# A change to a kernel

A Trainium2 kernel in raw Bass. Each change is traced through the code before it is run; then its result is given, and at the end why.

## The inputs

From the reference program:

~~~python
D_MODEL = 1024
BATCH = 1
SEQ = 512
DEPTH = 1
CHUNK = 64
EPS = 1e-6
MLA_HEADS = 8
MLA_Q_RANK = 384
MLA_KV_RANK = 256
MLA_NOPE = 64
MLA_ROPE = 32
MLA_V = 64
MLA_QK = MLA_NOPE + MLA_ROPE
ROPE_THETA = 10000.0
Q_BLOCK = 128
RWKV_HEADS = 8
RWKV_HEAD = 64
RWKV_DIM = RWKV_HEADS * RWKV_HEAD
W_LORA = 64
A_LORA = 64
G_LORA = 128
LN_X_EPS = 64e-5
MIX_WIDTH = MLA_HEADS * MLA_V + RWKV_DIM
MLA_COLS = MLA_Q_RANK + MLA_KV_RANK + MLA_ROPE
RWKV_COLS = 3 * RWKV_DIM + W_LORA + A_LORA + G_LORA
IN_COLS = MLA_COLS + RWKV_COLS
MLA_SPLITS = (MLA_Q_RANK, MLA_Q_RANK + MLA_KV_RANK)
RWKV_SPLITS = (RWKV_DIM, 2 * RWKV_DIM, 3 * RWKV_DIM, 3 * RWKV_DIM + W_LORA, 3 * RWKV_DIM + W_LORA + A_LORA)
PEER_HEADS = 8
N_KEYS = 128
N_EXPERTS = N_KEYS * N_KEYS
PEER_DQ = 256
PEER_DHALF = PEER_DQ // 2
PEER_TOPK = 16
TOK_BLOCK = 128
CONV_CH = D_MODEL // 2
CONV_K = 31
CONV_GROUPS = 8
POOL_CH = D_MODEL // 2
POOL_WINDOWS = (2, 4, 8, 16)
N_POOL_GROUPS = len(POOL_WINDOWS)
FFN_K = 3
def setup_inputs(seed=0):
    out = dict(first_inputs(seed))
    for name, value in second_inputs(seed + 1).items():
        if name != "x":
            out[name + "_2"] = value
    return out
def setup_inputs(seed=0):
    import zlib
    import numpy as np
    out = dict(_drawn_inputs(seed))
    spreads = {}
    factors = {'g_cq': 2.83,
     'g_qnorm': 2.874,
     'g_knorm': 3.053,
     'g_attn_out': 9.706,
     'w2': 2.963,
     'a0': 2.846,
     'ln_x_w': 14.013,
     'ln_x_b': 13.756,
     'g_ffn': 8.037,
     'b_ada_2': 8.0,
     'b_dw_a_2': 8.0,
     'ln_a_g_2': 200.0,
     'ln_a_b_2': 200.0,
     'pool_scale_2': 164.107,
     'ln1_b_2': 2.854,
     'b_dw_f_2': 27.502,
     'ln2_b_2': 2.831}
    for name, (base, spread) in spreads.items():
        noise = np.random.default_rng([zlib.crc32(name.encode()), seed]).standard_normal(out[name].shape)
        drawn = base * np.exp(spread * noise) if base else spread * noise
        out[name] = __import__('jax').numpy.asarray(drawn.astype(out[name].dtype))
    for name, factor in factors.items():
        out[name] = (out[name] * factor).astype(out[name].dtype)
    return out
~~~

## The kernel

This version passes the check below. Parts that the changes do not touch are left out, as marked.

~~~python
from contextlib import ExitStack
import numpy as np
import concourse.bass as bass
from concourse import mybir
ALU = mybir.AluOpType
ACT = mybir.ActivationFunctionType
F32 = mybir.dt.float32
I32 = mybir.dt.int32
U32 = mybir.dt.uint32
AX = mybir.AxisListType.X
P = 128
S = 512
NT = S // P
D = 1024
# ... lines 15 to 20 left out
DR = 32
HALF = DR // 2
QR = 384
KVR = 256
MLA_COLS = QR + KVR + DR
# ... lines 26 to 40 left out
    before = turn - (7 if turn < SEVEN + 7 else RING)
    return before if before >= 0 else None
def ring_uses(turn):
    before = ring_before(turn)
    return 1 if before is None else 1 + ring_uses(before)
# ... lines 46 to 56 left out
PSEL = NSEL // PARTS
# ... lines 58 to 78 left out
def conv_steps(t, k):
    if t < 3 or k < CONV_FROM:
        return range(0)
    return range(3 * (k - CONV_FROM) // 2, 3 * (k + 1 - CONV_FROM) // 2)
# ... lines 83 to 90 stand in the diff
    ("yT2", 2, 2), ("xT", 1, 1), ("pq", 16, 0), ("s", 4, 0), ("wo2", 8, 0), ("pq2", 16, 0), ("s2", 8, 0), ("acc", 46, 10), ("in2", 24, 4), ("ln", 0, 2), ("yb", 0, 8),
    ("pw", 0, 8), ("wout", 3, 13), ("up", 44, 0), ("down", 4, 4), ("end", 0, 0),
]
FIRST_A, FIRST_D = {}, {}
_a = _d = 0
# ... lines 96 to 102 stand in the diff
def unit_job(u):
    return FIRST_A["att"] + u + sum(pr_after(v) is not None for v in range(u))
def pr_job(m):
    if m < PR_EARLY:
        return FIRST_A["qkT"] + m
    return FIRST_A["att"] + 4 * (m - PR_EARLY) + 3 if m < PR_IN_ATT else FIRST_A["pr"] + m - PR_IN_ATT
def chain_a(c):
    return FIRST_A["chain"] + 3 * c + (0, 2, 4, 5)[c]
# ... lines 111 to 117 stand in the diff
FIRST_SCORE_AT = 11
def mix_steps(k):
    if k < MIX_FROM:
        return range(0)
# ... lines 122 to 173 left out
def build(nc, x, pos, cst, vec, row1, gffn, row2, w_in, w_uq, w_uk, w_uv, lora, w_o, w_pq, keys, uv,
          w_ada, w_in2, w_pw, w_pool, w_out, w_up, w_down, out):
    with ExitStack() as ctx:
        def sb(name, shape, dt=F32):
            return ctx.enter_context(nc.sbuf_tensor(name, shape, dt))
        X = sb("X", [P, NT, D])
        HN = sb("HN", [P, NT, D])
        HT = sb("HT", [P, KD, S])
        WR = sb("WR", [P, NWR, CH])
# ... lines 183 to 191 left out
        def vv(name, m=None):
            a, b = VEC[name]
            return V[:, a:b] if m is None else V[:, a + m:a + m + 1]
        def r1(name):
            return RW[:, ROW1[name][0]:ROW1[name][1]]
        def ar(a, n, *dims):
            v = AR[:, a:a + n]
            if len(dims) == 1:
                return v.rearrange("p (a b) -> p a b", a=dims[0])
            if len(dims) == 2:
                return v.rearrange("p (a b c) -> p a b c", a=dims[0], b=dims[1])
            return v
# ... lines 204 to 206 left out
        names = ["a_full", "a_free", "d_full", "d_free", "dve", "act",
                 "in_x", "in_const", "in_gffn", "in_row2", "out_done",
                 "xn", "xn2", "xn3", "xn4",
                 "cn", "qk_normed", "masked", "smax", "probs", "raw_used", "lora_in", "prt",
# ... lines 211 to 219 left out
        w_sem = [ctx.enter_context(nc.semaphore(f"w_slot{i}")) for i in range(NWR + 6)]
        uv_full = [ctx.enter_context(nc.semaphore(f"uv_full{i}")) for i in range(RING)]
        n = {nm: 0 for nm in names}
        def tell(ins, name):
            n[name] += 1
            ins.then_inc(s[name], 1)
        QK = ar(0, 6144).rearrange("p (t g d) -> p t g d", t=NT, g=2 * H)
        QKT = ar(6144, 8192, 2 * H)
        VA = ar(14336, 2048, NT)
        CT = ar(16384, 2560, 5)
        PM = ar(18944, 2688, NT)
        PB = ar(18944, 1024, 2)
        PT = ar(19968, 1024, 2)
        RT, KT, VT, LT = (ar(2048 * i, 2048, 4) for i in range(4))
        SG, CS, AT, KK, GT, E1, E2 = (ar(2048 * i, 2048, 4) for i in range(4, 11))
        RAW = ar(16384, 4 * 513, 4)
        RAWX = ar(20992, 3 * 513, 3)
# ... lines 237 to 240 left out
        MT, CTL, XI, ZI = VT, LT, E1, E2
        XP = HT[:, 4:8, :]
        XTS = WR[:, 0, :].rearrange("p (q c n) -> p q c n", q=4, n=P)
        UR64 = HN[0:64, :, 512:1024]
        BY_HALF = [0, 2, 4, 6, 1, 3, 5, 7]
        def XT(h):
            a = 512 * BY_HALF.index(h)
            return WR[:, 0, a:a + 512]
        MATS = [ar(4096, 3072).rearrange("p (m h n) -> p m h n", m=3, h=H),
                ar(18432, 3072).rearrange("p (m h n) -> p m h n", m=3, h=H)]
        FS = [ar(4096 + 3072, 1024, 2), ar(18432 + 3072, 1024, 2)]
        UV = AR[:, 0:RING * 2048].rearrange("p (r n) -> p r n", r=RING)
        QPT0 = ar(18432, 2048, 16)
        QPT = [ar(18432, 2048, 16), WR[:, 2, 2048:4096].rearrange("p (m n) -> p m n", m=16), ar(18432, 2048, 16)]
        ADAROW = [HN[:, i % 2 if i < 10 else 2, 512:1024] for i in range(12)]
        SS = [ar(20480, 2048), None, ar(20480, 2048), RW]
        def score(t, g):
            return HT[:, g // 2, P * (g % 2):P * (g % 2) + P] if t == 1 else SS[t][:, P * g:P * g + P]
        CAND = ar(16384, 2048)
        GF = C[:, CONST["lowrow"][0]:CONST["lowrow"][0] + D]
        ROWDIAG = CAND
        YAP1 = ar(16384, 4 * 414, 4)
        SGA1 = ar(18040, 1536, 4)
        CV1 = SGA1
        GA1 = ar(19576, 3072, 8)
        GB1 = HN[:, 0:3, :].rearrange("p t n -> p (t n)").rearrange("p (a b) -> p a b", a=8)
# ... lines 267 to 272 left out
        SGA = ar(0, 2048, 4)
        PO = ar(0, 2048, 4)
        YAP = ar(2048, 4 * 542, 4)
        UP = ar(4216, 4 * 528, 4)
        CV = ar(6328, 2048, 4)
        GA = ar(8376, 4096, 8)
        GB = ar(12472, 4096, 8)
        R2 = ar(16600, NROW2)
        MG = HT
        EQ = VT
        FT = ar(0, NF * S, NF)
        HT4 = ar(11264, 4096, 8)
        UR = HN.rearrange("p a b -> p (a b)")[:, 0:4 * 514].rearrange("p (a b) -> p a b", a=4)
        UC = HT[:, 0:4, :]
        sc_at = [0]
        def small(w, dt=F32):
# ... lines 289 to 292 left out
            return v if dt is F32 else v.bitcast(dt)
# ... lines 294 to 298 left out
        bon = small(32)
# ... lines 300 to 319 left out
        DOT = small(RING)
        GEL = small(RING)
        csil2 = small(8)
        STATE = [tmid, HN[:, NT - 1, 512:1024]]
        ffst = small(14 * NT)
        chunks = []
        HOME = [WR[:, i, :] for i in range(NWR)] + [ar(4096 * i, 4096) for i in range(3)] + [ar(14336, 2048), WR[:, 2, 2048:4096], WR[:, 2, 0:2048]]
        SLOTS = []
        def col_chunk(w, c0, w_cols, chan, job, k=KD):
            chunks.append((k * w_cols, w[:, c0:c0 + w_cols].rearrange("(k p) n -> p k n", p=P), k, chan, job))
        col_chunk(w_in, 0, 512, "a", FIRST_A["pm"] + 3)
        col_chunk(w_in, 512, 160, "d", FIRST_D["pm"] + 3)
        col_chunk(w_uq, 0, 768, "d", FIRST_D["q"] + 3, 3)
# ... lines 333 to 339 stand in the diff
            col_chunk(w_ada, 512 * i, 512, "a", chain_a(3) + 2 if i == 9 else ada_job(i))
        SLOTS += [i % 3 for i in range(12)]
        col_chunk(w_o, 0, 512, "a", FIRST_A["wo2"] + 2)
        col_chunk(w_o, 512, 512, "a", FIRST_A["s2"] + 7)
        SLOTS += [1, 2]
        for i in range(4):
            col_chunk(w_pq, 512 * i, 512, "a", FIRST_A["pq2"] + 3 if i == 2 else FIRST_A["pq"] + 15)
        chunks.append((2048, keys, 1, "a", FIRST_A["s"] + 3))
        col_chunk(w_pq, 512, 512, "a", FIRST_A["pq2"] + 7)
        chunks.append((2048, keys, 1, "a", FIRST_A["s2"] + 7))
        col_chunk(w_pq, 1536, 512, "a", FIRST_A["pq2"] + 11)
        col_chunk(w_pq, 0, 512, "a", FIRST_A["pq2"] + 15)
        SLOTS += [4, 5, 0, 3, 6, 1, 8, 0, 1]
        in2_order = [1, 0, 2, 3, 4, 5, 6]
        in2_last = [("a", 3), ("d", 3), ("a", 7), ("a", 11), ("a", 15), ("a", 19), ("a", 23)]
        for q, i in enumerate(in2_order):
            col_chunk(w_in2, 512 * i, 512, "a", half_job(4 * q + 3))
        for i, (ch, j) in zip(in2_order, in2_last):
            col_chunk(w_in2, 512 * i, 512, ch, (FIRST_A if ch == "a" else FIRST_D)["in2"] + j)
        chunks.append((1024, w_pool.rearrange("g p n -> p g n"), 4, "d", FIRST_D["yb"] + 7))
        chunks.append((4096, w_pw.rearrange("(k p) n -> p k n", p=P), 4, "d", FIRST_D["pw"] + 7))
        for i in range(2):
            col_chunk(w_out, 512 * i, 512, "d", FIRST_D["wout"] + 8 + i)
        for i in range(11):
            col_chunk(w_up, 512 * i, 512, "a", FIRST_A["up"] + 4 * i + 3)
        for i in range(6):
            k = min(4, NF - 4 * i)
            chunks.append((k * D, w_down[512 * i:512 * i + k * P, :].rearrange("(k p) n -> p k n", p=P), k, "down", i))
        SLOTS += [i % NWR for i in range(len(chunks) - len(SLOTS))]
        EARLIER = [[j for j in range(i) if SLOTS[j] == SLOTS[i]] for i in range(len(chunks))]
        s_down = ctx.enter_context(nc.semaphore("down_chunk"))
        CNUM = {}
        at = 0
        for nm, cnt in (("pm", 2), ("uq", 1), ("uk", 1), ("uv", 1), ("pr", 4), ("lora", 1), ("ada", 12),
                        ("wo", 2), ("pq", 4), ("keys", 1), ("pq1", 1), ("keys2", 1), ("pq3", 1), ("pq0", 1), ("in2a", 7), ("in2", 7), ("pool", 1), ("pw", 1), ("wout", 2), ("up", 11),
                        ("down", 6)):
            CNUM[nm] = at
            at += cnt
        assert at == len(chunks)
        def chunk(pe, number, k=None):
            cols, _, kk, _, _ = chunks[number]
            pe.wait_ge(w_sem[SLOTS[number]], 16 * (len(EARLIER[number]) + 1))
            return HOME[SLOTS[number]][:, 0:cols].rearrange("p (k n) -> p k n", k=k or kk)
        block = ctx.enter_context(nc.Block())
        @block.sync
        def _(sp):
            for t in range(NT):
                sp.dma_start(X[:, t, :], x[P * t:P * t + P, :]).then_inc(s["in_x"], 16)
            sp.dma_start(C[:, :], cst).then_inc(s["in_const"], 16)
            sp.dma_start(V[:, :], vec).then_inc(s["in_const"], 16)
            sp.dma_start(RW[:, 0:NROW1], row1).then_inc(s["in_const"], 16)
            sp.dma_start(posi[:, :], pos).then_inc(s["in_const"], 16)
            def load(i):
                cols, src, k, _, _ = chunks[i]
                if EARLIER[i]:
                    _, _, _, chan, job = chunks[EARLIER[i][-1]]
                    if chan == "down":
                        sp.wait_ge(s_down, job + 1)
                    else:
                        sp.wait_ge(s[chan + "_full"], job + 1)
                elif SLOTS[i] == 8:
                    sp.wait_ge(s["a_full"], FIRST_A["wo2"] + 4)
                elif SLOTS[i] == 7:
                    sp.wait_ge(s["a_full"], pr_job(3) + 1)
                elif SLOTS[i] in (3, 6):
                    sp.wait_ge(s["a_full"], chain_a(3) + 3)
                elif SLOTS[i] > 3:
                    sp.wait_ge(s["a_full"], chain_a(2) + 3)
                dst = HOME[SLOTS[i]][:, 0:cols]
                if len(src.shape) == 3:
                    dst = dst.rearrange("p (k n) -> p k n", k=k)
                sp.dma_start(dst, src).then_inc(w_sem[SLOTS[i]], 16)
            for i in range(len(chunks)):
                load(i)
                if i == CNUM["ada"] + 11:
                    sp.wait_ge(s["ct"], 4 * (LEVELS - 2))
                    sp.dma_start(GF, gffn).then_inc(s["in_gffn"], 16)
                if i == CNUM["wout"]:
                    sp.wait_ge(s["row2free"], 1)
                    sp.wait_ge(s["moved"], 4)
                    sp.wait_ge(s["pooled"], 4)
                    sp.dma_start(R2, row2).then_inc(s["in_row2"], 16)
            for t in range(NT):
                for half in range(2):
                    sp.wait_ge(s["fin"], 2 * t + half + 1)
                    sl = slice(512 * half, 512 * half + 512)
                    sp.dma_start(out[P * t:P * t + P, sl], X[:, t, sl]).then_inc(s["out_done"], 16)
            sp.wait_ge(s["out_done"], 32 * NT)
        @block.tensor
        def _(pe):
# ... lines 430 to 438 left out
            def transposes(chan, srcs, rows=P, cols=P):
                b = bank(chan)
                for i, src in enumerate(srcs):
                    ins = nc.tensor.transpose(b[0:cols, rows * i:rows * i + rows], src, ident[0:rows, 0:rows])
                full(chan, ins)
            def product(chan, pairs, w=512, rows=P):
                b = bank(chan)[0:rows, 0:w]
                for i, (lhsT, rhs) in enumerate(pairs):
                    ins = nc.tensor.matmul(b, lhsT, rhs, start=(i == 0), stop=(i == len(pairs) - 1))
                full(chan, ins)
            def turn_block(ready, t, chans):
                pe.wait_ge(s[ready], t + 1)
                for i in range(2):
                    transposes(chans[i], [HN[:, t, P * k:P * k + P] for k in range(4 * i, 4 * i + 4)])
            def turn(ready, count=1):
                for k in range(KD):
                    if k == 0:
                        pe.wait_ge(s[ready], NT * count)
                    transposes("ad"[k % 2], [HN[:, t, P * k:P * k + P] for t in range(NT)])
            pe.wait_ge(s["in_const"], 64)
            turn("xn")
            pe.wait_ge(s["a_free"], FIRST_A["pm"])
            pe.wait_ge(s["d_free"], FIRST_D["pm"])
            w0_, w1_ = chunk(pe, 0), chunk(pe, 1)
            for t in range(NT):
                product("d", [(HT[:, k, P * t:P * t + P], w1_[:, k, :]) for k in range(KD)], 160)
            for t in range(NT):
                product("a", [(HT[:, k, P * t:P * t + P], w0_[:, k, :]) for k in range(KD)])
# ... lines 467 to 471 left out
            uq = chunk(pe, CNUM["uq"])
            for t in range(NT):
                for half in range(2):
                    product("ad"[half], [(CT[:, k, P * t:P * t + P], uq[:, k, 384 * half:384 * half + 384])
                                         for k in range(3)], 384)
            uk, uvw = chunk(pe, CNUM["uk"]), chunk(pe, CNUM["uv"])
            for t in range(NT):
                product("a", [(CT[:, 3 + k, P * t:P * t + P], uk[:, k, :]) for k in range(2)])
                product("d", [(CT[:, 3 + k, P * t:P * t + P], uvw[:, k, :]) for k in range(2)])
            def projection(m):
                w = chunk(pe, CNUM["pr"] + m // 4)
                product("a", [(w[:, k, P * (m % 4):P * (m % 4) + P], HT[:, k, :]) for k in range(KD)])
            for m in range(PR_EARLY):
                projection(m)
            pe.wait_ge(s["qk_normed"], NT)
            for g in range(2 * H):
                transposes("ad"[g % 2], [QK[:, t, g, :] for t in range(NT)], P, DQK)
            pe.wait_ge(s["a_free"], FIRST_A["att"])
            pe.wait_ge(s["d_free"], FIRST_D["att"])
            pe.wait_ge(s["masked"], 2 * H)
            units = [(t, h) for t in range(NT) for h in range(H)]
            for u in range(len(units) + 2):
# ... lines 494 to 503 left out
                if u >= 2:
                    t, h = units[u - 2]
                    pe.wait_ge(s["d_free"], FIRST_D["att"] + (1 if u == 2 else 2 * (u - 2)))
                    product("d", [(PT[:, (u - 2) % 2, P * j:P * j + P], VA[:, j, 64 * h:64 * h + 64])
                                  for j in range(t + 1)], 64)
                if pr_after(u) is not None:
                    projection(pr_after(u))
            for m in range(PR_IN_ATT, 14):
                projection(m)
            def modulation_rows(i):
                w = chunk(pe, CNUM["ada"] + i)
# ... lines 515 to 526 left out
                full("a", ins)
            def modulation(first, last):
                for i in range(first, last):
                    modulation_rows(i)
# ... lines 531 to 537 stand in the diff
            for m in range(4):
                product("a", [(lw[0:64, P * m:P * m + P], LT[0:64, 2, :])])
            for m in range(4):
                product("a", [(lw[64:128, P * m:P * m + P], LT[64:128, 0, :])])
            pe.wait_ge(s["kx_sq"], 4)
            b = bank("d")
            for t in range(NT):
                for m in range(4):
                    o = 8 * t + 2 * m
                    ins = nc.tensor.matmul(b[:, o:o + 2], E1[:, m, P * t:P * t + P], cc("head2"),
                                           start=True, stop=True)
# ... lines 549 to 555 stand in the diff
                for t in range(NT):
                    o = 8 * t + 2 * m
                    for e in (0, 1):
                        ins = nc.tensor.matmul(b[64 * e:64 * e + 64, P * t:P * t + P],
# ... lines 560 to 566 stand in the diff
                for m in range(4):
                    o = 8 * t + 2 * m
# ... lines 569 to 574 stand in the diff
            modulation_columns(9)
            pe.wait_ge(s["rhat"], 2)
            fa, fz, fd = FIRST_A["inv"], FIRST_A["invz"], FIRST_D["invz"]
            pe.wait_ge(s["a_free"], fa)
# ... lines 579 to 643 left out
            for c in range(NT):
# ... lines 645 to 662 left out
                else:
                    pe.wait_ge(s["a_free"], fa)
                    pe.wait_ge(s["d_free"], FIRST_D["wo0"])
                    for half in range(2):
                        wo = chunk(pe, CNUM["wo"] + half)
                        product("d", [(y0(k), wo[:, k, :]) for k in range(KD)])
# ... lines 669 to 674 left out
                if c + 1 < NT:
                    b = bank("d")
                    for pr in range(4):
                        for i, (lhsT, rhs) in enumerate(((KTOK[:, c, :], VTOK[:, c, :]), (BTOK[:, c, :], sk_))):
                            for o in (0, 64):
                                hv = slice(P * pr + o, P * pr + o + 64)
                                ins = nc.tensor.matmul(b[o:o + 64, 64 * pr:64 * pr + 64], lhsT[:, hv], rhs[:, hv],
# ... lines 682 to 859 left out
            for i in range(1, 11):
                w = chunk(pe, CNUM["up"] + i)
                for m in range(4):
                    product("a", [(w[:, k, P * m:P * m + P], HT4[:, k, :]) for k in range(KD)])
# ... lines 864 to 871 left out
            for i in range(3):
                w = chunk(pe, CNUM["down"] + i)
# ... lines 874 to 881 left out
            for t in range(NT):
                for half in (1, 0):
                    for i in range(3, 6):
                        if t == 0 and half == 1:
                            w[i - 3] = chunk(pe, CNUM["down"] + i)
                        for kk in range(w[i - 3].shape[1]):
                            down(w[i - 3], i, kk, t, half)
        @block.scalar
        def _(act):
            A = nc.scalar.activation
            def take():
                j = n["a_free"]
                act.wait_ge(s["a_full"], j + 1)
                return PA[:, j % 4, :]
            def link():
                act.wait_ge(s["act"], n["act"])
            def turned(dst, scale=None, bias=None):
                for k in range(0, KD, 2):
                    tell(A(dst[:, k, :], take(), ACT.Identity, scale=scale(k) if scale else 1.0,
                           bias=bias(k) if bias else 0.0), "a_free")
            def turned_block(dst, t, k0, scale=None, bias=None):
                b = take()
                if scale is None:
                    tell(nc.scalar.copy(dst[:, k0:k0 + 4, P * t:P * t + P],
                                        b.rearrange("p (k n) -> p k n", k=4)), "a_free")
                    return
                for i in range(4):
                    k = k0 + i
                    tell(A(dst[:, k, P * t:P * t + P], b[:, P * i:P * i + P], ACT.Identity, scale=scale(k),
# ... lines 911 to 945 left out
            for m in range(NT, PR_EARLY):
# ... lines 947 to 950 left out
            for t in range(NT):
                for h in range(H):
# ... lines 953 to 955 left out
                    if u >= 2:
                        act.wait_ge(s["d_full"], FIRST_D["att"] + (1 if u == 2 else 2 * u - 4))
# ... lines 958 to 961 left out
                    if pr_after(u) is not None:
                        raw(pr_after(u))
                    u += 1
            for m in range(PR_IN_ATT, 14):
                raw(m)
            def modulation(first, last):
                for i in range(first, last):
                    tell(nc.scalar.copy(ADAROW[i], take()), "a_free")
                    if 0 < i < 10:
                        modulation_columns(i - 1)
            def modulation_columns(i):
                tell(nc.scalar.copy(modr[:, 4 * i:4 * i + 4], take()[:, 0:4]), "a_free")
            modulation(0, 1)
# ... lines 975 to 980 stand in the diff
                tell(A(AT[:, m, :], take(), ACT.Sigmoid, bias=vv("a0", m)), "a_free")
# ... lines 982 to 989 stand in the diff
            act.wait_ge(s["d_full"], FIRST_D["tok"])
            tell(A(E2[:, :, :], CS[:, :, :], ACT.Exp, scale=KAPPA), "rexp")
            act.wait_ge(s["Lm"], 3)
# ... lines 993 to 995 left out
            modulation(5, 10)
# ... lines 997 to 1013 left out
            for c in range(NT):
# ... lines 1015 to 1018 left out
                for i, dst in enumerate((FS[c % 2][:, 0, :], FS[c % 2][:, 1, :], HN[:, c, 512:1024])):
# ... lines 1020 to 1023 left out
                    tell(nc.scalar.copy(dst, take()), "a_free")
                if c < 2:
                    modulation(10 + c, 11 + c)
# ... lines 1027 to 1056 left out
            def mix_copy(b):
                tell(nc.scalar.copy(HN[:, 2 + b // 2, 512 * (b % 2):512 * (b % 2) + 512], take()), "a_free")
# ... lines 1059 to 1066 left out
            def half_copy(b):
                q, m = divmod(b, 4)
                dst = (SGA1[:, m, :], YAP1[:, m, 30:414], UP1[m // 2][:, m % 2, :], GA1[:, m, :], GA1[:, 4 + m, :],
                       GB1[:, m, :], GB1[:, 4 + m, :])[q]
                tell(nc.scalar.copy(dst, take()[:, 0:3 * P]), "a_free")
# ... lines 1072 to 1074 left out
            def sum_back(t):
                for half in range(2):
                    tell(nc.scalar.copy(HN[:, t, 512 * half:512 * half + 512], take()), "a_free")
# ... lines 1078 to 1178 left out
        def _(dve):
            tt, ts, stt = nc.vector.tensor_tensor, nc.vector.tensor_scalar, nc.vector.scalar_tensor_tensor
            ttr = nc.vector.tensor_tensor_reduce
            def take():
                j = n["d_free"]
                dve.wait_ge(s["d_full"], j + 1)
                return PD[:, j % 4, :]
# ... lines 1186 to 1189 left out
            def rstd(dst, scale, eps):
# ... lines 1191 to 1195 left out
                link(nc.vector.reciprocal(r_, dst))
                link(tt(v_, v_, r_, ALU.mult))
                link(stt(v_, v_, -0.5, r_, ALU.mult, ALU.mult))
                link(stt(dst, v_, 1.5, r_, ALU.add, ALU.mult))
            def turned_block(dst, t, scale=None, bias=None):
                b = take()
                if scale is None:
                    tell(nc.vector.tensor_copy(dst[:, 4:8, P * t:P * t + P],
                                               b.rearrange("p (k n) -> p k n", k=4)), "d_free")
                    return
                for k in range(4, 8):
                    tell(ts(dst[:, k, P * t:P * t + P], b[:, P * (k - 4):P * (k - 4) + P], scale(k), bias(k),
                            ALU.mult, ALU.add), "d_free" if k == 7 else "dve")
            def turned(dst, scale=None, bias=None):
                for k in range(1, KD, 2):
                    b = take()
                    if bias:
                        tell(ts(dst[:, k, :], b, scale(k), bias(k), ALU.mult, ALU.add), "d_free")
                    elif scale:
                        tell(ts(dst[:, k, :], b, scale(k), None, ALU.mult), "d_free")
                    else:
                        tell(nc.vector.tensor_copy(dst[:, k, :], b), "d_free")
            def rms_rows(ready):
                for t in range(NT):
                    link(ttr(HN[:, t, :], X[:, t, :], X[:, t, :], 1.0, 0.0, ALU.mult, ALU.add, st_a[:, t:t + 1]))
                rstd(st_a[:, 0:NT], 1.0 / D, EPS)
                for t in range(NT):
                    tell(ts(HN[:, t, :], X[:, t, :], st_a[:, t:t + 1], None, ALU.mult), ready)
            def rms_row(ready, t, gain):
                link(ttr(HN[:, t, :], X[:, t, :], X[:, t, :], 1.0, 0.0, ALU.mult, ALU.add, st_a[:, t:t + 1]))
                rstd(st_a[:, t:t + 1], 1.0 / D, EPS)
                tell(stt(HN[:, t, :], X[:, t, :], st_a[:, t:t + 1], gain, ALU.mult, ALU.mult), ready)
# ... lines 1228 to 1252 left out
                tell(nc.vector.tensor_copy(PM[:, t, 512:672], take()[:, 0:160]), "d_free")
            dve.wait_ge(s["d_free"], n["d_free"])
            TMP = HN[:, 0:2, :].rearrange("p a b -> p (a b)")
            dve.wait_ge(s["a_full"], FIRST_A["pm"])
            dve.wait_ge(s["d_full"], FIRST_D["pm"])
            for t in range(NT):
                st = st_a[:, 8 + 2 * t:10 + 2 * t]
                dve.wait_ge(s["a_free"], FIRST_A["pm"] + t + 1)
# ... lines 1261 to 1266 left out
            for t in range(NT):
                link(nc.vector.tensor_copy(QK[:, t, H:2 * H, DN:DQK],
                                           PM[:, t, QR + KVR:MLA_COLS].unsqueeze(1).broadcast_to([P, H, DR])))
# ... lines 1270 to 1276 left out
                tell(nc.vector.tensor_copy(VA[:, t, :], take()), "d_free")
            dve.wait_ge(s["d_free"], n["d_free"])
            dve.wait_ge(s["a_free"], FIRST_A["qkT"])
# ... lines 1280 to 1284 left out
            for t in range(NT):
# ... lines 1286 to 1302 left out
                link(tt(t2, ro[2], ro[3], ALU.add), "qk_normed")
                link()
            for g in range(1, 2 * H, 2):
                tell(nc.vector.tensor_copy(QKT[0:DQK, g, :], take()[0:DQK, :]), "d_free")
            def mix(m):
                dst = (RT, KT, VT, LT)[m // 4][:, m % 4, :]
                dve.wait_ge(s["a_free"], pr_job(m) + 1)
                raw = raw_rows(m)
# ... lines 1311 to 1318 stand in the diff
                    t, h = units[u]
                    nk = P * (t + 1)
                    dve.wait_ge(s["a_full"], unit_job(u) + 1)
# ... lines 1322 to 1327 stand in the diff
                    if u >= 3:
                        dve.wait_ge(s["d_full"], FIRST_D["att"] + 2 * (u - 3) + 3)
                    tell(nc.vector.tensor_copy(PT[:, (u - 1) % 2, 0:P * (t + 1)], b[:, 0:P * (t + 1)]), "d_free")
                if u >= 2:
                    t, h = units[u - 2]
                    b = take()
# ... lines 1334 to 1343 stand in the diff
            for m in range(4):
                link(ts(KK[:, m, :], KT[:, m, :], vv("k_k", m), None, ALU.mult))
                tell(tt(E1[:, m, :], KK[:, m, :], KK[:, m, :], ALU.mult), "kx_sq")
            b = take()
            link(ts(rsum, b[:, 0:32], 1e-24, None, ALU.max), "d_free")
            tell(dve.nop(), "var")
            dve.wait_ge(s["a_free"], FIRST_A["lora"] + 8)
# ... lines 1351 to 1357 left out
                link(tt(KT[:, m, :], KT[:, m, :], E2[:, m, :], ALU.mult))
                link(stt(E1[:, m, :], RT[:, m, :], vv("r_k", m), KT[:, m, :], ALU.mult, ALU.mult))
            tell(dve.nop(), "rkk")
# ... lines 1361 to 1373 stand in the diff
            mid, end = cs4[:, :, :, 63:64].squeeze(3), cs4[:, :, :, 127:128].squeeze(3)
            md = st_a[:, 44:60].rearrange("p (m c) -> p m c", m=4)
            link(nc.vector.tensor_copy(md, mid))
# ... lines 1377 to 1386 left out
                tell(nc.vector.tensor_copy(VTOK[:, t, :], take()), "d_free")
# ... lines 1388 to 1398 left out
            def attention_squares(t):
                o3 = heads_of(HN[:, t, 0:512])
# ... lines 1401 to 1414 left out
            def attention_scale(t):
                o3 = heads_of(HN[:, t, 0:512])
                at = 32 * (t // 2) + 8 * (t % 2)
                link(tt(o3, o3, cosb[:, at:at + 8].unsqueeze(2).broadcast_to([P, H, 64]), ALU.mult))
                link(tt(HN[:, t, 0:512], HN[:, t, 0:512], r1("g_attn"), ALU.mult))
# ... lines 1420 to 1436 left out
            dve.wait_ge(s["a_full"], ada_job(9) + 1)
# ... lines 1438 to 1448 left out
                tell(nc.vector.tensor_copy(BTOK[:, t, :], take()), "d_free")
            for lev in range(1, LEVELS - 1):
                top = lev == LEVELS - 2
                for q in range(4):
# ... lines 1453 to 1462 left out
                    else:
# ... lines 1464 to 1467 left out
                        dve.wait_ge(s["a_full"], fz + 4 * (lev - 1) + q + 1)
# ... lines 1469 to 1472 left out
                tell(nc.vector.tensor_copy(XTS[0:64, q, :, 64:128], blocks(b[0:64, :])), "d_free")
# ... lines 1474 to 1479 left out
            def output_norm(t):
# ... lines 1481 to 1483 left out
                y = HN[:, t, 512:1024]
# ... lines 1485 to 1509 left out
            for c in range(NT):
                if c + 1 < NT:
                    matrices(c + 1)
                if c + 1 < NT:
# ... lines 1514 to 1516 left out
                    if c > 0:
                        dve.wait_ge(s["a_full"], chain_a(c - 1) + 3)
# ... lines 1519 to 1535 left out
                    tell(nc.vector.tensor_copy(y0_half(1), b.rearrange("p (a b n) -> p a b n", a=2, b=2)), "d_free")
# ... lines 1537 to 1546 left out
            tell(nc.vector.tensor_copy(HT[:, 4:8, 0:P], take().rearrange("p (k n) -> p k n", k=4)), "d_free")
# ... lines 1548 to 1613 left out
            def select_part(part, step):
                h0 = HEADS * part
                cols = slice(PSEL * part, PSEL * part + PSEL)
# ... lines 1617 to 1619 left out
                acc_ = [score(0, 0)[:, cols], score(0, 1)[:, cols]]
                eq = CAND.rearrange("p (k a) -> p k a", k=NSEL)[:, cols, :]
# ... lines 1622 to 1632 left out
                elif step == 11:
                    g3 = GATE[:, 0, cols].rearrange("p (h k) -> p h k", h=HEADS)
                    p3 = tpv[:, cols].rearrange("p (h k) -> p h k", h=HEADS)
# ... lines 1636 to 1638 left out
                    tell(ts(places[0], tpu[:, cols], 4, None, ALU.logical_shift_right), "dve")
                    tell(ts(places[1], tpu[:, cols], 15, None, ALU.bitwise_and), "dve")
                    dve.wait_ge(s["topk"], part + 1)
                elif step < 18:
                    q, i = divmod(step - 12, 3)
                    if i == 0:
                        link(nc.vector.tensor_copy(tpv[:, cols], places[q]))
                        tell(tt(eq, tpv[:, cols].unsqueeze(2).broadcast_to([P, PSEL, TOPK]),
# ... lines 1647 to 1654 left out
                else:
                    link(stt(acc_[0], acc_[0], float(NK), acc_[1], ALU.mult, ALU.add))
                    link(nc.vector.tensor_copy(IDX[:, 0, cols], acc_[0]), "idx")
# ... lines 1658 to 1663 left out
            def mixed(t, step):
                r_, w_, v_ = root[:, 0:1], root[:, 16:17], st_a[:, t:t + 1]
                link()
                if step == 0:
                    dve.wait_ge(s["a_free"], FIRST_A["wo2"] + 2 * (t - 1))
                    link(tt(X[:, t, :], X[:, t, :], HN[:, t, :], ALU.add))
                elif step == 1:
                    link(ttr(HN[:, t, :], X[:, t, :], X[:, t, :], 1.0, 0.0, ALU.mult, ALU.add, v_))
# ... lines 1672 to 1679 left out
                else:
                    tell(stt(HN[:, t, :], X[:, t, :], v_, GF, ALU.mult, ALU.mult), "xn2")
            def layer_rows(ready, t, src, dst, gain=None, shift=None):
                st = ffst[:, 14 * t:14 * t + 14]
                for i in range(2):
                    tell(nc.vector.bn_stats(st[:, 6 * i:6 * i + 6], src[:, 512 * i:512 * i + 512]), "dve")
# ... lines 1686 to 1688 left out
                if gain is None:
                    tell(ts(dst, src, st[:, 12:13], st[:, 13:14], ALU.subtract, ALU.mult), ready)
                else:
                    link(stt(dst, src, st[:, 12:13], gain, ALU.subtract, ALU.mult))
                    link(stt(dst, dst, st[:, 13:14], shift, ALU.mult, ALU.add), ready)
            def layer_step(step, t):
                st = ffst[:, 14 * t:14 * t + 14]
                src, v_ = X[:, t, :], st[:, 13:14]
                link()
                if step == 0:
                    for i in range(2):
                        tell(nc.vector.bn_stats(st[:, 6 * i:6 * i + 6], src[:, 512 * i:512 * i + 512]), "dve")
# ... lines 1701 to 1711 left out
                else:
                    tell(ts(HN[:, t, :], src, st[:, 12:13], v_, ALU.subtract, ALU.mult), "xn3")
            for step in range(PART_STEPS):
                select_part(0, step)
            projected(1)
            for t in (2, 3):
                turned_block(HT, t)
# ... lines 1719 to 1725 stand in the diff
                    link(ts(modc[:, o + 8:o + 16], modc[:, o + 8:o + 16], 1.0, None, ALU.add))
            def sum_out(t):
                for half in range(2):
                    b = take()
                    ins = nc.vector.tensor_copy(HN[:, t, 512 * half:512 * half + 512], b)
                    link(ins, "d_free")
                tell(dve.nop(), "sum_out")
            def added(t):
                dve.wait_ge(s["a_free"], back_job(t) + 2)
                link(tt(X[:, t, :], X[:, t, :], HN[:, t, :], ALU.add))
# ... lines 1736 to 1746 left out
            for t in range(NT):
                for k in range(NSEL):
# ... lines 1749 to 1786 left out
                    if ring_before(turn_) is not None:
                        dve.wait_ge(s["gelu"], ring_before(turn_) + 1)
                    ttr(UV[:, j, 0:D], UV[:, j, 0:D], HN[:, t, :], 1.0, 0.0, ALU.mult, ALU.add,
# ... lines 1790 to 1792 left out
            layer_rows("xn3", NT - 1, X[:, NT - 1, :], HN[:, NT - 1, :])
# ... lines 1794 to 1838 left out
            dve.wait_ge(s["a_full"], FIRST_A["in2"])
# ... lines 1840 to 1920 left out
        def _(pool):
# ... lines 1922 to 1928 left out
            for t in range(NT):
                pool.wait_ge(s["idx"], 1 if t == 0 else t + PARTS)
                for i in range(NSEL):
# ... lines 1932 to 1934 left out
                    if turn < 6:
                        pool.wait_ge(s["a_full"], FIRST_A["pq"] + 4 * (turn // 2) + 4)
                    if turn == SEVEN + 7:
                        pool.wait_ge(s["a_full"], FIRST_A["s"] + 4)
# ... lines 1939 to 1962 left out
            for m, w in enumerate(POOL):
                u = UP[:, m, :]
                src = u
# ... lines 1966 to 1968 left out
                while step < w:
                    dst = bufs_[i % 2]
# ... lines 1971 to 1973 left out
                    src = dst
# ... lines 1975 to 1980 left out
def kernel(**inputs):
# ... lines 1982 to 1987 left out
    def cols(v):
# ... lines 1989 to 2000 left out
    lora = _np.concatenate([_np.concatenate([f("w2")[0], f("a2")[0]], 0), f("g2")[0]], 1)
# ... lines 2002 to 2022 left out
~~~

## The check

Each version is built for the chip and then run in the instruction-level simulator with its race detector on. The run must end, and the outputs must be finite and agree with the reference within bounds. A version can fail by a data race, a semaphore race, a deadlock, NaN or inf, wrong values, a read of memory that it has not written, or a refusal by the build. The simulator fills memory that was never written with NaN and refuses most reads of bytes that still belong to an earlier tile.

## Change 1, to the kernel above

~~~diff
--- before.py
+++ after.py
@@ -83,8 +83,8 @@
 CH = 4096
 NWR = 3
 JOBS = [
-    ("hT", 4, 4), ("pm", 4, 4), ("cT", 3, 2), ("q", 4, 4), ("kv", 4, 4), ("qkT", 14, 8),
-    ("att", 38, 64), ("pr", 2, 0), ("ada0", 1, 0), ("lora", 12, 0), ("ada1", 19, 0), ("kn", 0, 5), ("bonus", 0, 1),
+    ("hT", 4, 4), ("pm", 4, 4), ("cT", 3, 2), ("q", 4, 4), ("kv", 4, 4), ("qkT", 15, 8),
+    ("att", 37, 64), ("pr", 2, 0), ("ada0", 3, 0), ("lora", 12, 0), ("ada1", 17, 0), ("kn", 0, 5), ("bonus", 0, 1),
     ("tok", 0, 4),
     ("inv", 8, 4), ("tok2", 4, 4), ("invz", 24, 44), ("chain", 17, 28),
     ("wo0", 0, 2), ("x0", 1, 1), ("pq0", 16, 0), ("s0", 4, 0), ("yT", 1, 1), ("wo", 0, 2),
@@ -96,7 +96,7 @@
 for _name, _na, _nd in JOBS:
     FIRST_A[_name], FIRST_D[_name] = _a, _d
     _a, _d = _a + _na, _d + _nd
-PR_EARLY, PR_IN_ATT = 6, 12
+PR_EARLY, PR_IN_ATT = 7, 12
 def pr_after(u):
     m = PR_EARLY + (u - 2) // 3
     return m if (u - 2) % 3 == 0 and PR_EARLY <= m < PR_IN_ATT else None
@@ -111,7 +111,7 @@
 def ada_job(i):
     if i >= 10:
         return chain_a(i - 10) + 3
-    return FIRST_A["ada1"] + 2 * (i - 1) if i > 0 else FIRST_A["ada0"]
+    return FIRST_A["ada1"] + 2 * (i - 2) if i > 1 else FIRST_A["ada0"] + i
 SCORE_AT = 117
 def last_steps(k):
     return range(min(4 * k, 4 * KD), min(4 * k + 4, 4 * KD))
@@ -333,7 +333,7 @@
         chunks.append((1024, w_uk.rearrange("(k p) n -> p k n", p=P), 2, "d", FIRST_D["kv"] + 3))
         chunks.append((1024, w_uv.rearrange("(k p) n -> p k n", p=P), 2, "d", FIRST_D["kv"] + 3))
         for i, w in enumerate((512, 512, 512, 256)):
-            col_chunk(w_in, MLA_COLS + 512 * i, w, "a", pr_job(4 * i + 3) if i < 3 else FIRST_A["lora"] + 11)
+            col_chunk(w_in, MLA_COLS + 512 * i, w, "a", pr_job(min(4 * i + 3, 13)))
         chunks.append((1024, lora, 1, "a", FIRST_A["lora"] + 11))
         SLOTS += [0, 1, 2, 0, 1, 2, 0, 1, 2, 7]
         for i in range(12):
@@ -531,7 +531,7 @@
                     if 0 < i < 10:
                         modulation_columns(i - 1)
             pe.wait_ge(s["csil"], 1)
-            modulation(0, 1)
+            modulation(0, 2)
             lw = chunk(pe, CNUM["lora"], 1)[:, 0, :]
             pe.wait_ge(s["lora_in"], 2)
             pe.wait_ge(s["prt"], 14)
@@ -549,7 +549,7 @@
             full("d", ins)
             for t in range(NT):
                 product("a", [(LT[:, 3, P * t:P * t + P], lw[:, 512:1024])])
-            modulation(1, 3)
+            modulation(2, 3)
             pe.wait_ge(s["kr"], 1)
             for m in range(4):
                 b = bank("d")
@@ -560,7 +560,6 @@
                                                rsum[:, o + e:o + e + 1].broadcast_to([P, 64]), ident,
                                                start=True, stop=True)
                 full("d", ins)
-            modulation(3, 5)
             pe.wait_ge(s["rkk"], 1)
             b = bank("d")
             for t in range(NT):
@@ -569,6 +568,7 @@
                     ins = nc.tensor.matmul(b[:, o:o + 2], E1[:, m, P * t:P * t + P], cc("head2"),
                                            start=True, stop=True)
             full("d", ins)
+            modulation(3, 5)
             for t in range(NT):
                 transposes("d", [VT[:, m, P * t:P * t + P] for m in range(4)])
             modulation(5, 10)
@@ -975,6 +975,7 @@
             act.wait_ge(s["prt"], 14)
             tell(A(LT[0:64, 2, :], LT[0:64, 0, :], ACT.Tanh), "lora_in")
             tell(A(LT[:, 3, :], LT[:, 1, :], ACT.Sigmoid), "lora_in")
+            modulation(1, 2)
             for m in range(4):
                 tell(A(SG[:, m, :], take(), ACT.Sigmoid, bias=vv("w0", m)), "a_free")
             for m in range(4):
@@ -982,8 +983,7 @@
             roots(rsum)
             for t in range(NT):
                 tell(nc.scalar.copy(GT[:, t, :], take()), "a_free")
-            modulation(1, 3)
-            modulation(3, 5)
+            modulation(2, 5)
             act.wait_ge(s["Lm"], 1)
             tell(A(fdec[:, :], fdec[:, :], ACT.Exp, scale=-KAPPA), "rexp")
             act.wait_ge(s["Lm"], 2)
@@ -1311,8 +1311,6 @@
                 link(tt(dst, raw[:, 0:512], raw[:, 1:513], ALU.subtract))
                 link(stt(dst, dst, vv("mu", m), raw[:, 1:513], ALU.mult, ALU.add), "raw_used")
                 tell(dve.nop(), "prt")
-            for m in range(2):
-                mix(m)
             units = [(t, h) for t in range(NT) for h in range(H)]
             for u in range(len(units) + 2):
                 if u < len(units):
@@ -1322,6 +1320,8 @@
                     b = PA[:, unit_job(u) % 4, 0:nk]
                     link(nc.vector.tensor_reduce(nmax[:, u:u + 1], b, AX, ALU.max))
                     tell(ts(nmax[:, u:u + 1], nmax[:, u:u + 1], -DQK ** -0.5, None, ALU.mult), "smax")
+                if u < PR_EARLY:
+                    mix(u)
                 if 1 <= u <= len(units):
                     t, h = units[u - 1]
                     b = take()
@@ -1334,10 +1334,8 @@
                     dve.wait_ge(s["a_free"], unit_job(u - 2) + 1)
                     link(nc.vector.reciprocal(st_a[:, 32:33], rsum[:, u - 2:u - 1]))
                     link(ts(HN[:, t, 64 * h:64 * h + 64], b[:, 0:64], st_a[:, 32:33], None, ALU.mult), "d_free")
-                if u + 2 < PR_EARLY:
-                    mix(u + 2)
-                if pr_after(u - 2) is not None:
-                    mix(pr_after(u - 2))
+                if pr_after(u - 5) is not None:
+                    mix(pr_after(u - 5))
             dve.wait_ge(s["d_free"], n["d_free"])
             for m in range(PR_IN_ATT, 14):
                 mix(m)
@@ -1361,13 +1359,13 @@
             for m in range(4):
                 b = take()
                 link(tt(KK[:, m, :], KK[:, m, :], b, ALU.mult), "d_free")
-            b = take()
-            tell(nc.vector.tensor_copy(bon[:, :], b[:, 0:32]), "d_free")
             for m in range(4):
                 for c in range(NT):
                     sl = slice(P * c, P * c + P)
                     tell(nc.vector.tensor_tensor_scan(CS[:, m, sl], cc("ones"), SG[:, m, sl], 0.0,
                                                       ALU.mult, ALU.add), "dve")
+            b = take()
+            tell(nc.vector.tensor_copy(bon[:, :], b[:, 0:32]), "d_free")
             link()
             cs4 = CS.rearrange("p m (c n) -> p m c n", c=NT)
             f4 = fdec.rearrange("p (m c) -> p m c", m=4)
@@ -1719,7 +1717,7 @@
             gates_part(0)
             turned_block(HT, 1)
             def modulation_sums():
-                dve.wait_ge(s["a_free"], FIRST_A["ada1"] + 23)
+                dve.wait_ge(s["a_free"], FIRST_A["ada1"] + 21)
                 for o in (0, 16):
                     src_ = modr[:, 24 * o // 16:24 * o // 16 + 16]
                     link(tt(modc[:, o:o + 16], src_, vv("b_mod")[:, o:o + 16], ALU.add))
~~~

### Trace

1. The hunks in order:
 - JOBS counts: `qkT` a 14→15, `att` a 38→37, `ada0` 1→3, `ada1` 19→17.
 - `PR_EARLY` 6→7.
 - `ada_job` re-based.
 - Release job of the `pr` chunks: the fourth moves from `FIRST_A["lora"] + 11` to `pr_job(13)`.
 - PE: `modulation(0, 2)` before lora, `modulation(2, 3)` after the gate products, `modulation(3, 5)` moved behind the `rkk` matmuls.
 - ACT: `modulation(1, 2)` added after `lora_in`, then `modulation(2, 5)`.
 - DVE: mixes moved into the attention loop, scan moved ahead of the `bon` copy.
 - `modulation_sums` waits on +21 instead of +23.

2. Job totals. Old a-channel sum from `qkT` through `ada1`: 14+38+2+1+12+19 = 86. New: 15+37+2+3+12+17 = 86. `qkT` holds 7 early projections and 8 even transposes, 15. `att` holds 32 scores and projections 7..11, 37. `ada0` holds rows 0, rows 1 and columns 0, 3. `ada1` holds rows 2..9 with columns 1..8, plus `modulation_columns(9)`, 17. Later FIRST_A values are unchanged, and `ada1` itself starts 2 later, so +21 names the same absolute job as +23. The counts agree.

3. `pr_after` with PR_EARLY 7: u=2 gives m=7, u=5 gives 8, u=14 gives 11, u=17 gives 12, which is excluded. `pr_job(7)` = att+3, after scores 0, 1, 2. `pr_job(11)` = att+19, after 15 scores and 4 projections. The formula holds.

4. `ada_job`: ada_job(0) = ada0, ada_job(1) = ada0+1 (rows 1 precede columns 0), ada_job(2) = ada1, ada_job(9) = ada1+14, the eighth row pair. All match PE order.

5. Could the PE and ACT orders of modulation deadlock? PE issues rows 0, rows 1, columns 0, then waits for `lora_in` 2 and `prt` 14. ACT takes rows 0, waits for `prt` 14, tells `lora_in` twice, and only then takes rows 1 and columns 0. The dependence of columns 0 on ADAROW[0] is satisfied by the copy of rows 0, and there are four a-banks. DVE supplies `prt` from projections already taken. No cycle appears in the printed lines; the inside of `modulation_columns` on PE is left out.

6. For i < 10, ADAROW alternates `HN[:, i % 2, 512:1024]`. ADAROW[2] replaces ADAROW[0]; ACT writes it after taking rows 2, which PE issues after columns 0. The Trainium skill's tensor page states that matmuls complete in program order, so the full count of rows 2 covers the read by columns 0. Closed.

7. Mixes on DVE. New: `mix(u)` for u=0..6, then `pr_after(u - 5)`: u=7 gives 7, u=10 gives 8, u=19 gives 11, then 12 and 13 after the loop. All fourteen run, in order. RAW has 4 rows and RAWX 3, seven in all, so seven early projections can each hold a row. Projection 7 comes at ACT's u=2, and mix(0) at DVE's u=0; projection 8 at u=5, with mix(1) at u=1. `raw_rows` and the wait in `raw` are left out. The destinations RT, KT, VT cover AR 0..6144, the QK area, whose transposes end before DVE takes g=15. LT (6144..) is written by m=12, 13 after the loop. No failure in printed lines.

8. Scan and `bon` exchange: the scan reads SG and writes CS; the copy reads its d-bank and writes `bon`. PE's d order is unchanged, and the following `link()` still stands. ACT's later `modulation(2, 5)` matches rows 2, columns 1, through columns 3, in the order PE issues them. Closed.

9. The release of the fourth `pr` chunk. `col_chunk(w_in, ..., pr_job(min(4 * i + 3, 13)))` for i=3 gives `pr_job(13)` = FIRST_A["pr"]+1. Projection 13 is the last reader of that chunk, so for its own bytes the release is right. Which chunk loads on that release, and does it cover only those bytes?
 - Chunk numbers: pm 0,1; uq 2; uk 3; uv 4; pr 5..8; lora 9; ada 10..21.
 - `SLOTS += [0, 1, 2, 0, 1, 2, 0, 1, 2, 7]`: chunk 8 is in slot 2, lora in slot 7; `i % 3` puts ada 2 (chunk 12) in slot 2.
 - HOME: indices 0..2 are WR, 3..5 are `ar(4096 * i, 4096)`, 6 is `ar(14336,2048)`, and 7 is `WR[:, 2, 2048:4096]`.

10. So lora, 1024 columns, lies in WR[:, 2, 2048:3072], inside slot 2's row. Chunk 8 has 8*256 = 2048 columns, WR[:, 2, 0:2048], and leaves lora alone. Chunk 12 has 8*512 = 4096 columns, all of WR[:, 2, 0:4096], lora's bytes included.

11. What orders chunk 12's load after lora's readers? `EARLIER[i]` lists only equal slots, so for chunk 12 it is 2, 5, 8, and lora (slot 7) is absent. The wait is chunk 8's: `sp.wait_ge(s[chan + "_full"], job + 1)`. Formerly job was `FIRST_A["lora"] + 11`, the last gate product reading `lw[:, 512:1024]`, so that wait also guarded lora. Now it is a_full ≥ FIRST_A["pr"]+2, before ada0 and all 12 lora jobs. SP's earlier loads of ada 0 and ada 1 wait for `pr_job(7)` and `pr_job(11)`, earlier still. No other wait stands in `load` for slot 2.

12. Meanwhile PE, after projection 13, runs rows 0, rows 1 and columns 0, waits for `lora_in` and `prt`, and then reads `lw[0:64, ...]`, `lw[64:128, ...]` and later `lw[:, 512:1024]`. PE's wait for lora is on w_sem[7] only, which the ada 2 DMA does not touch. The DMA writing columns 2048..3071 is therefore unordered with twelve lora products. It is not ordered after lora's own landing by a wait in SP either; the Trainium skill's DMA page says that two DMAs are not ordered by queue, only by a completion wait.

13. Weighing: the counts, ring, banks and modulation order hold as far as printed. The ada 2 load over lora's weights is present on every schedule, since no semaphore path from the lora products reaches it. Wrong decay and gate values would follow, but the race detector should report the unordered write and read first. The forecast is a data race in WR[:, 2, 2048:3072].

Verdict before the run: it fails with a data race (chance of passing: 3 in 100).

### Result

The version failed with a data race.

~~~text
RaceCondition: Single-core race (core 0)
WRITE(WR) without proper synchronization with prior op WRITE(WR) that updates w_slot7 to 16, but this WRITE only waited on w_slot7 >= 0. Both are SDMA packets (numbered per (queue, engine) ring, over the whole run, in the order their producers registered them): prior is packets on HWDGE queue of SP (qSPDynamicHW) engines 0,1,2,3,4,5,6,7,8,9,10,11,12,13,14,15 (#17 on engine 0); current is packets on HWDGE queue of SP (qSPDynamicHW) engines 0,1,2,3,4,5,6,7,8,9,10,11,12,13,14,15 (#20 on engine 0): same ring (engine 0), but no packet from #17 up to (not including) #20 carries DMB or WB, and a bit  [cut]
Prior Instruction I-76 :  SP DMACopy wait:S[a_full]>=23 out=[dt.float32@WR_set+10240:[[12288, 128], [1, 1024]]] in=[dt.float32@in_lora_set:[[1024, 128], [1, 1024]]] queue=qSPDynamicHW mode=Copy oob_is_err=True cce_op=AluOpType.bypass single_packet=False ant_dge_precooked=True  update:S[w_slot7]+=16
Current Instruction I-82 :  SP DMACopy wait:S[a_full]>=73 out=[dt.float32@WR_set+8192:[[12288, 128], [512, 8], [1, 512]]] in=[dt.float32@in_w_ada_set+1024:[[6144, 128], [786432, 8], [1, 512]]] queue=qSPDynamicHW mode=Copy oob_is_err=True cce_op=AluOpType.bypass single_packet=False ant_dge_precooked=True  update:S[w_slot2]+=16
~~~

## Trying a fix

Step 11 found this fault: `pr_job(13)` gives the wait `a_full>=73` of I-82, the ada 2 load into slot 2, whose row holds lora's bytes, written by I-76 (`w_slot7`). The cut message names the two writes. One repair is to hold I-82 until the twelve lora products have completed, as `FIRST_A["lora"] + 11` did.

~~~diff
--- before.py
+++ after.py
@@ -334,5 +334,5 @@
         chunks.append((1024, w_uv.rearrange("(k p) n -> p k n", p=P), 2, "d", FIRST_D["kv"] + 3))
         for i, w in enumerate((512, 512, 512, 256)):
-            col_chunk(w_in, MLA_COLS + 512 * i, w, "a", pr_job(min(4 * i + 3, 13)))
+            col_chunk(w_in, MLA_COLS + 512 * i, w, "a", pr_job(4 * i + 3) if i < 3 else FIRST_A["lora"] + 11)
         chunks.append((1024, lora, 1, "a", FIRST_A["lora"] + 11))
         SLOTS += [0, 1, 2, 0, 1, 2, 0, 1, 2, 7]
~~~

The ada 2 load now waits for `a_full` 88. The PE reaches that count after its wait on `w_slot7` and after its last read of lora, so both orders hold. No deadlock follows: rows 0 and 1 need only ada 0 and ada 1, which SP loads earlier. No count or space changes. The remaining risk is a second fault in left-out lines, such as the raw rows with seven early projections. Chance of passing: 85 in 100.

The patched version passed the check.

The run confirms that the wait for 88 orders the ada 2 load behind lora's landing and its twelve reads in the simulator; the patched version was not run on a chip. The patch cures the fault. It gives up one part of the change, the earlier release of the fourth `pr` chunk, and the ada loads behind it in SP's order wait too. The risk named for the raw rows was a guess at left-out lines, and did not show.

## Why change 1 failed

The rule, from the code: where a slot was used before, `load` waits only for the release job of the last chunk with the same slot number (`EARLIER`), so a buffer that aliases the row under another slot number is not seen. Before the change lora was protected only because `FIRST_A["lora"] + 11`, there a wait for 86, was also the last lora product, which itself came after PE's wait for lora's landing.

A chip would be exposed too: one ring does not order two writes, and nothing keeps the ada 2 load from overwriting weights that the twelve products still need (not run).

The trace in hindsight. The forecast was right, by the real cause. Steps 9 to 11 decided it, and step 12 also named the pair that the message prints, lora's landing against the ada load. Step 13 is false at "should report the unordered write and read first": the detector reported two writes. Step 5 and step 7 rested partly on left-out lines (`modulation_columns`, `raw_rows`), of which the failing run's message says nothing. The patched version keeps the new counts, the seventh early projection, the moved mixes and the new modulation order, and its pass showed no fault in them together; none was run alone.

To carry over. When a chunk's release job is made earlier, list every buffer that aliases, under another slot number or another name, the bytes of the loads that can now start earlier, and check whether the old, later release was what ordered those too.
